# A change to a kernel

A Trainium2 kernel in Tile. Each change is traced through the code before it is run; then its result is given, and at the end why.

## The inputs

From the reference program:

~~~python
D_MODEL = 2048
BATCH = 1
SEQ = 256
DEPTH = 1
CHUNK = 64
MIX_W = D_MODEL // 2
N_BRANCH = 3
LRU_W = MIX_W
LRU_BLOCKS = 16
LRU_BW = LRU_W // LRU_BLOCKS
CONV_W = 4
LRU_C = 8.0
ATT_HEADS = 8
ATT_HD = MIX_W // ATT_HEADS
ATT_LEFT_CHUNKS = 8
ATT_BAND = (ATT_LEFT_CHUNKS + 1) * CHUNK
MAX_REL = 128
N_REL = 2 * MAX_REL + 1
SSM_W = MIX_W
SSM_GROUP = 16
SSM_G = SSM_W // SSM_GROUP
SSM_P = 64
FFN_HIDDEN = -(-8 * D_MODEL // (3 * 256)) * 256
IN_SPLITS = [LRU_W, LRU_W, MIX_W, MIX_W, MIX_W, SSM_W]
IN_W = sum(IN_SPLITS) + N_BRANCH * D_MODEL
NORM_EPS = 1e-6
MASK_VALUE = -1e30
kernel_name = "hybrid_gated_lru_chunkattn_s5_encoder"
~~~

The reference program's inputs, by name, type and shape:

~~~text
x: float32 [1, 256, 2048]
norm_mix_g: float32 [1, 2048]
w_in: float32 [1, 2048, 12288]
gate_bias: float32 [1, 3, 2048]
lru_conv_w: float32 [1, 4, 1024]
lru_conv_b: float32 [1, 1024]
lru_wa: float32 [1, 16, 64, 64]
lru_ba: float32 [1, 1024]
lru_wx: float32 [1, 16, 64, 64]
lru_bx: float32 [1, 1024]
lru_lambda: float32 [1, 1024]
attn_rel_bias: float32 [1, 8, 257]
ssm_a_re: float32 [1, 64, 64]
ssm_a_im: float32 [1, 64, 64]
ssm_b_re: float32 [1, 64, 64, 16]
ssm_b_im: float32 [1, 64, 64, 16]
ssm_c_re: float32 [1, 64, 16, 64]
ssm_c_im: float32 [1, 64, 16, 64]
ssm_d: float32 [1, 1024]
ssm_log_step: float32 [1, 64]
ssm_w_glu: float32 [1, 1024, 2048]
w_branch: float32 [1, 3, 1024, 2048]
w_out: float32 [1, 2048, 2048]
norm_ffn_g: float32 [1, 2048]
w_ffn_gate: float32 [1, 2048, 5632]
w_ffn_up: float32 [1, 2048, 5632]
w_ffn_down: float32 [1, 5632, 2048]
norm_final_g: float32 [2048]
~~~

## The kernel

This version passes the check below.

~~~python
import math
from contextlib import ExitStack
import numpy as np
import concourse.bass as bass
import concourse.tile as tile
from concourse import mybir
from concourse._compat import with_exitstack
F32 = mybir.dt.float32
F32R = mybir.dt.float32r
BF16 = mybir.dt.bfloat16
I32 = mybir.dt.int32
AF = mybir.ActivationFunctionType
ALU = mybir.AluOpType
AX = mybir.AxisListType
P = 128
S = 256
D = 2048
KT = D // P
MW = 1024
HID = 5632
NH = 8
EPS = 1e-6
MASK = -1e30
UK = 2
PRIO = 400
LOOK = 2
HOLD = 2
HBUF = 7
BUDGET = 1.45
WARM = 10
MAGIC = 12582912.0
LOG2E = 1.4426950408889634
LN2_HI = 0.693359375
LN2_LO = -2.12194440e-4
TWO_PI = 2.0 * math.pi
PI_C1 = 6.28125
PI_C2 = float(np.array([np.float32(TWO_PI - PI_C1).view(np.uint32) & np.uint32(0xFFFFF000)], np.uint32).view(np.float32)[0])
PI_C3 = float(TWO_PI - PI_C1 - PI_C2)
SIN_S = 6.283185005187988
RB_EXT = 384
C_ID = 0
C_IOTA = 128
C_BM = 384
C_CM = 386
C_HPI = 390
C_TINY = 391
C_N = 392
R_G2, R_CW, R_CB, R_BA, R_BX, R_LAM, R_D = 0, 16, 48, 56, 64, 72, 80
R_N = 88
@with_exitstack
def trunk(
    ctx: ExitStack, tc: tile.TileContext,
    x, norm_mix_g, w_in, gate_bias, lru_conv_w, lru_conv_b, lru_wa, lru_ba, lru_wx, lru_bx,
    lru_lambda, attn_rel_bias, ssm_a_re, ssm_a_im, ssm_b_re, ssm_b_im, ssm_c_re, ssm_c_im,
    ssm_d, ssm_log_step, ssm_w_glu, w_branch, w_out, norm_ffn_g, w_ffn_gate, w_ffn_up,
    w_ffn_down, norm_final_g, consts, out,
):
    nc = tc.nc
    vec, act, pe = nc.vector, nc.scalar, nc.tensor
    x, out, w_in, w_glu, w_out = x[0], out[0], w_in[0], ssm_w_glu[0], w_out[0]
    w_gate, w_up, w_down = w_ffn_gate[0], w_ffn_up[0], w_ffn_down[0]
    const = ctx.enter_context(tc.tile_pool(name="const", bufs=1))
    wp = ctx.enter_context(tc.tile_pool(name="wp", bufs=3))
    big = ctx.enter_context(tc.tile_pool(name="big", bufs=1))
    tp = ctx.enter_context(tc.tile_pool(name="tp", bufs=2))
    pm = ctx.enter_context(tc.tile_pool(name="pm", bufs=4, space=bass.MemoryType.PSUM))
    ps = ctx.enter_context(tc.tile_pool(name="ps", bufs=4, space=bass.MemoryType.PSUM))
    def sm(name):
        return ps.tile([P, 512], F32, tag="sm", name=name)
    xa = big.tile([P, 2, D], F32, tag="A", name="xa")
    cst = const.tile([P, C_N], F32, name="cst")
    g1r = const.tile([KT, P], F32, name="g1r")
    with tc.high_priority(offset=2 * PRIO):
        nc.sync.dma_start(cst[:, :P], consts[:, :P])
        nc.sync.dma_start(g1r, norm_mix_g[0].rearrange("(k p) -> k p", p=P))
    warm = tp.tile([P, 512], BF16, tag="t", name="warm")
    wsc = const.tile([P, 1], F32, name="wsc")
    nc.gpsimd.memset(warm, 0.0)
    nc.gpsimd.memset(wsc, 1.0)
    act.activation(wsc, wsc, AF.Sqrt)
    wps = sm("warm_ps")
    for _ in range(WARM):
        pe.matmul(wps, warm[:, :P], warm, start=True, stop=True)
    ident = cst[:, C_ID:C_ID + P]
    iota = cst[:, C_IOTA:C_IOTA + S]
    g1 = const.tile([P, KT], F32, name="g1")
    with tc.high_priority(offset=2 * PRIO):
        tps = sm("g1_ps")
        pe.transpose(tps[:, :KT], g1r, ident[:KT, :KT])
        vec.tensor_copy(g1, tps[:, :KT])
    prm = const.tile([P, R_N], F32, name="prm")
    def load_params():
        act.dma_start(cst[:, P:], consts[:, P:])
        prm_r = const.tile([P, P], F32, name="prm_r")
        act.dma_start(prm_r[R_G2:R_G2 + 16], norm_ffn_g[0].rearrange("(k p) -> k p", p=P))
        act.dma_start(prm_r[R_CW:R_CW + 32], lru_conv_w[0].rearrange("c (k p) -> (c k) p", p=P))
        for r0, src in ((R_CB, lru_conv_b), (R_BA, lru_ba), (R_BX, lru_bx), (R_LAM, lru_lambda), (R_D, ssm_d)):
            act.dma_start(prm_r[r0:r0 + 8], src[0].rearrange("(k p) -> k p", p=P))
        tps = sm("prm_ps")
        pe.transpose(tps[:, :R_N], prm_r[:R_N, :], ident[:R_N, :R_N])
        vec.tensor_copy(prm, tps[:, :R_N])
    def split(dst_hi, dst_lo, src, scale=None):
        if scale is None:
            act.copy(dst_hi, src)
            vec.tensor_sub(dst_lo, src, dst_hi.bitcast(F32))
        else:
            act.activation(dst_hi, src, AF.Identity, scale=scale)
            vec.scalar_tensor_tensor(dst_lo, src, scale, dst_hi.bitcast(F32), ALU.mult, ALU.subtract)
    def rstd_of(dst, ss, scr):
        v, t = scr[:, 0:2], scr[:, 2:4]
        vec.tensor_scalar(v, ss, 1.0 / D, EPS, ALU.mult, ALU.add)
        act.activation(t, v, AF.Sqrt)
        vec.reciprocal(dst, t)
        vec.tensor_mul(t, dst, dst)
        vec.tensor_mul(t, t, v)
        vec.tensor_scalar(t, t, -0.5, 1.5, ALU.mult, ALU.add)
        vec.tensor_mul(dst, dst, t)
    def expacc(dst, src, pool, tag):
        n = src.shape[-1]
        xc, kf, r = (pool.tile([P, n], F32, tag=f"{tag}{i}", name=f"{tag}{i}") for i in range(3))
        ki = pool.tile([P, n], I32, tag=f"{tag}3", name=f"{tag}3")
        vec.tensor_scalar(xc, src, -104.0, 89.0, ALU.max, ALU.min)
        vec.tensor_scalar(kf, xc, LOG2E, MAGIC, ALU.mult, ALU.add)
        vec.tensor_scalar(kf, kf, MAGIC, None, ALU.subtract)
        vec.scalar_tensor_tensor(r, kf, -LN2_HI, xc, ALU.mult, ALU.add)
        vec.scalar_tensor_tensor(r, kf, -LN2_LO, r, ALU.mult, ALU.add)
        vec.tensor_scalar(ki, kf, 127.0, 0.0, ALU.add, ALU.max)
        vec.tensor_scalar(ki, ki, 23, None, ALU.logical_shift_left)
        vec.tensor_scalar(xc, r, 1.0 / 5040, None, ALU.mult)
        for c in (720, 120, 24, 6, 2, 1):
            vec.scalar_tensor_tensor(xc, xc, 1.0 / c, r, ALU.add, ALU.mult)
        vec.tensor_scalar(xc, xc, 1.0, None, ALU.add)
        vec.tensor_mul(dst, xc, ki.bitcast(F32))
    steps = []
    def add_job(src, kt, c0, body, pre=None):
        for k0 in range(0, kt, UK):
            steps.append((src, k0, c0, body, kt, pre if k0 == 0 else None))
    def load_unit(st, idx):
        src, k0, c0, _, _, _ = st
        raw = wp.tile([P, UK, 512], F32, tag="raw", name="raw", bufs=3)
        if idx > 1:
            nc.sync.dma_start(
                raw, src[k0 * P:(k0 + UK) * P, c0:c0 + 512].rearrange("(k p) n -> p k n", p=P))
        parts = []
        for kk in range(UK):
            if idx <= 1:
                nc.sync.dma_start(raw[:, kk, :], src[(k0 + kk) * P:(k0 + kk + 1) * P, c0:c0 + 512])
            if idx in place:
                hi, lo = place[idx](kk)
            else:
                hi = wp.tile([P, 512], F32R, tag="hi", name="hi", bufs=HBUF)
                lo = wp.tile([P, 512], F32R, tag="lo", name="lo", bufs=HBUF)
            split(hi, lo, raw[:, kk, :])
            parts.append((hi, lo))
        return parts
    def as_body(get_x, evac):
        acc = {}
        def body(k0, kt, parts):
            xh, xl = get_x()
            if k0 == 0:
                for h in range(2):
                    acc[h] = pm.tile([P, 512], F32, tag="mm", name="mm")
            for kk, (hi, lo) in enumerate(parts):
                k = k0 + kk
                for h in range(2):
                    hs = slice(h * P, (h + 1) * P)
                    pe.matmul(acc[h], xh[:, k, hs], hi, start=k == 0, stop=False)
                    pe.matmul(acc[h], xh[:, k, hs], lo, start=False, stop=False)
                    pe.matmul(acc[h], xl[:, k, hs], hi, start=False, stop=k == kt - 1)
            if k0 + UK == kt:
                evac(acc)
        return body
    state = {"loaded": 0, "done": 0}
    queue, deferred = [], []
    on_load, on_step, place = {}, {}, {}
    def run_steps(bg, budget):
        while state["done"] < len(steps):
            while state["loaded"] < min(len(steps), state["done"] + LOOK + 1):
                with tc.high_priority(offset=PRIO):
                    if state["loaded"] in on_load:
                        on_load[state["loaded"]]()
                    queue.append(load_unit(steps[state["loaded"]], state["loaded"]))
                state["loaded"] += 1
            src, k0, c0, body, kt, pre = steps[state["done"]]
            if pre is not None:
                pre()
            if state["done"] in on_step:
                on_step[state["done"]]()
            parts = queue.pop(0)
            late = deferred[:]
            deferred.clear()
            body(k0, kt, parts)
            for fn in late:
                fn()
            state["done"] += 1
            bg(budget)
    xth = big.tile([P, KT, S], F32R, tag="TH", name="xth")
    xtl = big.tile([P, KT, S], F32R, tag="TL", name="xtl")
    def transpose_tokens(src, kt0, name):
        t = sm(name)
        for i in range(2):
            for h in range(2):
                pe.transpose(t[:, i * S + h * P:i * S + (h + 1) * P], src(h, kt0 + i), ident)
        return t
    def load_x(c):
        nc.sync.dma_start(
            xa[:, :, c * 256:(c + 1) * 256],
            x[:, c * 256:(c + 1) * 256].rearrange("(h p) d -> p h d", p=P),
        )
    def prep_x(c):
        with tc.high_priority(offset=PRIO):
            t = transpose_tokens(lambda h, k: xa[:, h, k * P:(k + 1) * P], 2 * c, "xt_ps")
            for i in range(2):
                k = 2 * c + i
                split(xth[:, k, :], xtl[:, k, :], t[:, i * S:(i + 1) * S], g1[:, k:k + 1])
    mix = ctx.enter_context(ExitStack())
    mx = mix.enter_context(tc.tile_pool(name="mx", bufs=1))
    ss = const.tile([P, 2], F32, name="ss")
    scr = const.tile([P, 4], F32, name="scr")
    rstd = const.tile([P, 2], F32, name="rstd")
    ssx = const.tile([P, 2, 2], F32, name="ssx")
    def x_square(i):
        h, q = divmod(i, 2)
        junk = mx.tile([P, MW], F32, tag=f"y{i % 2}", name="junk")
        act.activation(junk, xa[:, h, q * MW:(q + 1) * MW], AF.Square, accum_out=ssx[:, h, q:q + 1])
        if i == 3:
            vec.tensor_reduce(ss, ssx, AX.X, ALU.add)
            rstd_of(rstd, ss, scr)
    u = mx.tile([P, NH, 2, P], F32, name="u")
    yt = {}
    O_LX, O_LG, O_Q, O_K, O_V, O_U, O_G = 0, 1024, 2048, 3072, 4096, 5120, 6144
    ready = set()
    def proj_job(off, evac, pre=None):
        add_job(w_in, KT, off, as_body(lambda: (xth, xtl), evac), pre)
    def fm_evac(name, dst):
        def evac(acc):
            t = tp.tile([P, 2, 512], F32, tag="t", name="tm")
            for h in range(2):
                act.activation(t[:, h, :], acc[h], AF.Identity, scale=rstd[:, h:h + 1])
            def late():
                for m in (0, 2):
                    tt = transpose_tokens(lambda h, k: t[:, h, k * P:(k + 1) * P], m, "fm_ps")
                    vec.tensor_copy(dst(m), tt.rearrange("p (k s) -> p k s", k=2))
                ready.add(name)
            deferred.append(late)
        return evac
    for hf in range(2):
        def evac_u(acc, hf=hf):
            for h in range(2):
                act.activation(u[:, 4 * hf:4 * hf + 4, h, :], acc[h].rearrange("p (a b) -> p a b", b=P),
                               AF.Identity, scale=rstd[:, h:h + 1])
            ready.add(f"u{hf}")
        proj_job(O_U + hf * 512, evac_u)
    lru = {}
    def lru_tiles(hf):
        def pre():
            xp = mx.tile([P, 4, S + 3], F32, tag="m4", name="xp", bufs=5)
            vec.memset(xp[:, :, 0:3], 0.0)
            lru[hf] = [xp, None]
        return pre
    def gate_tile(hf):
        def pre():
            lru[hf][1] = mx.tile([P, 4, S + 3], F32, tag="m4", name="gt", bufs=5)
        return pre
    for hf in range(2):
        proj_job(O_LX + hf * 512, fm_evac(f"lx{hf}", lambda m, hf=hf: lru[hf][0][:, m:m + 2, 3:]), lru_tiles(hf))
        proj_job(O_LG + hf * 512, fm_evac(f"lg{hf}", lambda m, hf=hf: lru[hf][1][:, m:m + 2, :S]), gate_tile(hf))
    merged = {}
    gb = {}
    def gate_jobs(br):
        def pre():
            if br == 0:
                merged[0] = big.tile([P, 2, D], F32, tag="B", name="merged")
                gb[br] = merged[0]
            else:
                gb[br] = big.tile([P, 2, D], F32, tag="A", name=f"gb{br}")
            act.dma_start(gb[br][:, 0, :], gate_bias[0, br].partition_broadcast(P))
        for n in range(4):
            cs = slice(n * 512, (n + 1) * 512)
            def evac(acc, cs=cs):
                g = gb[br]
                for h in (1, 0):
                    vec.scalar_tensor_tensor(g[:, h, cs], acc[h], rstd[:, h:h + 1], g[:, 0, cs], ALU.mult, ALU.add)
                    act.activation(g[:, h, cs], g[:, h, cs], AF.Tanh, scale=0.5)
            proj_job(O_G + br * D + n * 512, evac, pre if n == 0 else None)
    def branch_jobs(br, need):
        for n in range(4):
            cs = slice(n * 512, (n + 1) * 512)
            pre = (lambda: drain(need)) if n == 0 else None
            get = lambda: yt[br]
            if br == 2:
                tg = {}
                def evac_glu(acc, tg=tg):
                    t = tp.tile([P, 2, 512], F32, tag="t", name="tg")
                    for h in range(2):
                        act.activation(t[:, h, :], acc[h], AF.Tanh, scale=0.5)
                    tg[0] = t
                add_job(w_glu, NH, n * 512, as_body(get, evac_glu), pre)
                pre = None
            def evac(acc, n=n, cs=cs, tg=tg if br == 2 else None):
                g, m = gb[br], merged[0]
                for h in range(2):
                    if br == 0:
                        vec.scalar_tensor_tensor(m[:, h, cs], m[:, h, cs], 1.0, acc[h], ALU.add, ALU.mult)
                    elif br == 1:
                        vec.scalar_tensor_tensor(g[:, h, cs], g[:, h, cs], 1.0, acc[h], ALU.add, ALU.mult)
                        vec.tensor_add(m[:, h, cs], m[:, h, cs], g[:, h, cs])
                    else:
                        t = tg[0]
                        vec.scalar_tensor_tensor(t[:, h, :], t[:, h, :], 1.0, acc[h], ALU.add, ALU.mult)
                        vec.scalar_tensor_tensor(t[:, h, :], g[:, h, cs], 1.0, t[:, h, :], ALU.add, ALU.mult)
                        vec.scalar_tensor_tensor(m[:, h, cs], t[:, h, :], 0.5, m[:, h, cs], ALU.mult, ALU.add)
                if br == 2:
                    deferred.append(lambda: merged_transposes(n))
            add_job(w_branch[0, br], NH, n * 512, as_body(get, evac), pre)
    mt = {}
    def merged_transposes(n):
        if n == 0:
            mt[0] = (big.tile([P, KT, S], F32R, tag="TH", name="mth"), big.tile([P, KT, S], F32R, tag="TL", name="mtl"))
        mh, ml = mt[0]
        for k0 in (4 * n, 4 * n + 2):
            t = transpose_tokens(lambda h, k: merged[0][:, h, k * P:(k + 1) * P], k0, "mt_ps")
            v = t.rearrange("p (k s) -> p k s", k=2)
            split(mh[:, k0:k0 + 2, :], ml[:, k0:k0 + 2, :], v)
    gate_jobs(0)
    branch_jobs(0, "lru")
    qkv = {}
    def qkv_tile(nm, hf):
        def pre():
            if nm == "v":
                qkv[nm, hf] = mx.tile([P, 2, 512], F32, tag="m4", name="v", bufs=5)
            else:
                qkv[nm, hf] = mx.tile([P, 4, S], F32, tag="m4", name=nm, bufs=5)
        return pre
    for hf in range(2):
        for nm, off in (("q", O_Q), ("k", O_K)):
            proj_job(off + hf * 512, fm_evac(f"{nm}{hf}", lambda m, hf=hf, nm=nm: qkv[nm, hf][:, m:m + 2, :]),
                     qkv_tile(nm, hf))
        def evac_v(acc, hf=hf):
            for h in range(2):
                act.activation(qkv["v", hf][:, h, :], acc[h], AF.Identity, scale=rstd[:, h:h + 1])
            ready.add(f"v{hf}")
        proj_job(O_V + hf * 512, evac_v, qkv_tile("v", hf))
    gate_jobs(1)
    branch_jobs(1, "att")
    gate_jobs(2)
    branch_jobs(2, "s5")
    def gen_lru():
        lam = prm[:, R_LAM:R_LAM + 8]
        lp = const.tile([P, 9, 8], F32, name="lp")
        ab, e, s, s2, pl, sp2, sp4n, hba, hbx = (lp[:, i, :] for i in range(9))
        vec.scalar_tensor_tensor(ab, lam, -1.0, lam, ALU.mult, ALU.min)
        expacc(e, ab, const, "ea")
        vec.tensor_scalar(s, e, 2.0, None, ALU.add)
        vec.reciprocal(s, s)
        vec.tensor_mul(s, s, e)
        vec.tensor_mul(s2, s, s)
        vec.tensor_scalar(pl, s2, 1.0 / 15, None, ALU.mult)
        for c in (13, 11, 9, 7, 5, 3):
            vec.scalar_tensor_tensor(pl, pl, 1.0 / c, s2, ALU.add, ALU.mult)
        vec.scalar_tensor_tensor(pl, pl, 1.0, s, ALU.add, ALU.mult)
        vec.tensor_scalar(ab, lam, -1.0, 0.0, ALU.mult, ALU.max)
        vec.scalar_tensor_tensor(pl, pl, 2.0, ab, ALU.mult, ALU.add)
        vec.tensor_scalar(sp2, pl, 2.0, None, ALU.mult)
        vec.tensor_scalar(sp4n, pl, -4.0, None, ALU.mult)
        vec.tensor_scalar(hba, prm[:, R_BA:R_BA + 8], 0.5, None, ALU.mult)
        vec.tensor_scalar(hbx, prm[:, R_BX:R_BX + 8], 0.5, None, ALU.mult)
        yield 3.0
        for hf in range(2):
            while not (f"lx{hf}" in ready and f"lg{hf}" in ready):
                yield None
            if hf == 0:
                yt[0] = tuple(mx.tile([P, NH, S], F32R, tag=f"y{i}", name=f"ya{i}") for i in range(2))
                lt = big.tile([P, 4, 4, S], F32, tag="A", name="lt")
            xp, gt = lru[hf]
            bd = mx.tile([P, 2, 4, P], F32, tag="bd", name="bd")
            vec.memset(bd, 0.0)
            for i, w in enumerate((lru_wa, lru_wx)):
                for e in range(2):
                    act.dma_start(
                        bd[64 * e:64 * e + 64, i, :, 64 * e:64 * e + 64],
                        w[0].rearrange("(j e) k n -> e k j n", e=2)[e, :, 4 * hf:4 * hf + 4])
            gt = gt[:, :, :S]
            xc = mx.tile([P, 4, S + 3], F32, tag="m4", name="xc", bufs=5)[:, :, :S]
            t1, t2, t3, t4 = (lt[:, i] for i in range(4))
            for m in range(4):
                j = 4 * hf + m
                def col(r):
                    return prm[:, r + j:r + j + 1]
                vec.tensor_scalar(xc[:, m, :], xp[:, m, 0:S], col(R_CW), col(R_CB), ALU.mult, ALU.add)
                for c in range(1, 4):
                    vec.scalar_tensor_tensor(xc[:, m, :], xp[:, m, c:c + S], col(R_CW + 8 * c), xc[:, m, :],
                                             ALU.mult, ALU.add)
                yield 1.5
            yield -0.1
            for m in range(4):
                j = 4 * hf + m
                pr = sm("lru_ps")
                pe.matmul(pr[:, :S], bd[:, 0, m, :], xc[:, m, :], start=True, stop=True)
                pe.matmul(pr[:, S:], bd[:, 1, m, :], xc[:, m, :], start=True, stop=True)
                act.activation(t1[:, m, :], pr[:, :S], AF.Tanh, bias=hba[:, j:j + 1], scale=0.5)
                act.activation(t2[:, m, :], pr[:, S:], AF.Tanh, bias=hbx[:, j:j + 1], scale=0.5)
                yield 0.2
            yield 0.0
            for m in range(4):
                j = 4 * hf + m
                act.activation(t3[:, m, :], t1[:, m, :], AF.Exp, bias=sp4n[:, j:j + 1], scale=sp4n[:, j:j + 1])
                act.activation(t1[:, m, :], t1[:, m, :], AF.Tanh, bias=sp2[:, j:j + 1], scale=sp2[:, j:j + 1])
            vec.tensor_scalar(t3, t3, 0.5, 0.5, ALU.mult, ALU.add)
            vec.scalar_tensor_tensor(t4, t1, 1.0, t3, ALU.add, ALU.mult)
            yield 1.7
            vec.scalar_tensor_tensor(t3, t4, 2.0, t3, ALU.subtract, ALU.mult)
            vec.tensor_mul(t1, t1, t3)
            yield 2.2
            vec.scalar_tensor_tensor(t4, t1, 1.0, t1, ALU.add, ALU.mult)
            vec.tensor_scalar(t1, t1, 2.0, 1.0, ALU.mult, ALU.add)
            for m in (0, 2):
                act.activation(t4[:, m:m + 2], t4[:, m:m + 2], AF.Sqrt, bias=cst[:, C_TINY:C_TINY + 1], scale=-1.0)
            yield 1.7
            vec.memset(t1[:, :, 0:1], 0.0)
            vec.scalar_tensor_tensor(t2, t2, 1.0, xc, ALU.add, ALU.mult)
            for m in (0, 2):
                act.activation(gt[:, m:m + 2], gt[:, m:m + 2], AF.Gelu_apprx_tanh)
            vec.tensor_mul(t2, t2, t4)
            yield 2.2
            fl = lambda t: t.rearrange("p a b -> p (a b)")
            vec.tensor_tensor_scan(fl(t3), fl(t1), fl(t2), 0.0, ALU.mult, ALU.add)
            vec.tensor_mul(t3, t3, gt)
            yield 2.2
            for m in (0, 2):
                ms = slice(4 * hf + m, 4 * hf + m + 2)
                split(yt[0][0][:, ms, :], yt[0][1][:, ms, :], t3[:, m:m + 2])
            yield 1.1
    def gen_att():
        while "k0" not in ready:
            yield None
        rbs = mx.tile([NH, RB_EXT], F32, tag="pt", name="rbs", bufs=2)
        act.dma_start(rbs[:, :257], attn_rel_bias[0])
        vec.tensor_copy(rbs[:, 257:], rbs[:, 256:257].to_broadcast([NH, RB_EXT - 257]))
        scratch = tc.dram_tile([NH, RB_EXT], F32, name="rb_scratch")
        act.dma_start(scratch, rbs)
        yield 1.0
        first = True
        for hf in range(2):
            while not all(f"{n}{hf}" in ready for n in "qkv"):
                yield None
            if first:
                yt[1] = tuple(mx.tile([P, NH, S], F32R, tag=f"y{i}", name=f"yb{i}") for i in range(2))
                first = False
            q, k, v = (qkv[n, hf] for n in "qkv")
            bt = mx.tile([P, 2, 4, P], F32, tag="bd", name="bt")
            for i in range(2):
                a = scratch[4 * hf:4 * hf + 4, 1 + P * i:2 + P * i]
                act.dma_start(bt[:, i], bass.AP(tensor=a.tensor, offset=a.offset, ap=[[1, P], [RB_EXT, 4], [1, P]]))
            vec.memset(bt[0:64, 0, :, 0:64], MASK)
            for pr in range(2):
                s = mx.tile([P, 2, 384], F32, tag="s", name="s", bufs=2)
                st = mx.tile([P, 3, 2, 2], F32, tag="st", name="st", bufs=2)
                for i in range(2):
                    m = 2 * pr + i
                    h = 4 * hf + m
                    sp = sm("sc_ps")
                    pe.matmul(sp[:, 0:P], q[:, m, 0:P], k[:, m, 0:P], start=True, stop=True)
                    pe.matmul(sp[:, P:3 * P], q[:, m, P:], k[:, m, :], start=True, stop=True)
                    sv = sp[:, :384].rearrange("p (a b) -> p a b", a=3)
                    dv = s[:, i, :].rearrange("p (a b) -> p a b", a=3)
                    b0 = bt[:, 0, m, ::-1].unsqueeze(1).to_broadcast([P, 2, P])
                    sc = P ** -0.5
                    vec.scalar_tensor_tensor(dv[:, 0::2, :], sv[:, 0::2, :], sc, b0, ALU.mult, ALU.add)
                    vec.scalar_tensor_tensor(dv[:, 1, :], sv[:, 1, :], sc, bt[:, 1, m, ::-1], ALU.mult, ALU.add)
                yield 1.1
                vec.tensor_reduce(st[:, 0, 0, :], s[:, :, 0:P], AX.X, ALU.max)
                vec.tensor_reduce(st[:, 0, 1, :], s[:, :, P:], AX.X, ALU.max)
                vec.tensor_scalar(st[:, 0], st[:, 0], -1.0, None, ALU.mult)
                for i in range(2):
                    for w, cs in ((0, slice(0, P)), (1, slice(P, 384))):
                        act.activation(s[:, i, cs], s[:, i, cs], AF.Exp, bias=st[:, 0, w, i:i + 1],
                                       accum_out=st[:, 1, w, i:i + 1])
                vec.reciprocal(st[:, 2], st[:, 1])
                yield 0.6
                for i in range(2):
                    for w, cs in ((0, slice(0, P)), (1, slice(P, 384))):
                        vec.tensor_scalar(s[:, i, cs], s[:, i, cs], st[:, 2, w, i:i + 1], None, ALU.mult)
                yield -0.7
                pts = []
                for i in range(2):
                    tps = sm("pt_ps")
                    for b in range(3):
                        pe.transpose(tps[:, b * P:(b + 1) * P], s[:, i, b * P:(b + 1) * P], ident)
                    pt = mx.tile([P, 384], F32, tag="pt", name="pt", bufs=2)
                    act.copy(pt, tps[:, :384])
                    pts.append(pt)
                yield -0.1
                for i in range(2):
                    m = 2 * pr + i
                    h = 4 * hf + m
                    pt = pts[i]
                    op = sm("o_ps")
                    vs = slice(m * P, (m + 1) * P)
                    pe.matmul(op[:, 0:P], v[:, 0, vs], pt[:, 0:P], start=True, stop=True)
                    pe.matmul(op[:, P:S], v[:, 0, vs], pt[:, P:2 * P], start=True, stop=False)
                    pe.matmul(op[:, P:S], v[:, 1, vs], pt[:, 2 * P:], start=False, stop=True)
                    split(yt[1][0][:, h, :], yt[1][1][:, h, :], op[:, :S])
                yield 0.7
    def gen_s5():
        rows = mx.tile([32, 3, P], F32, tag="s", name="s5rows", bufs=2)
        act.dma_start(rows[:, 0, :], ssm_a_re[0].rearrange("(j g) p -> j (g p)", g=2))
        act.dma_start(rows[:, 1, :], ssm_a_im[0].rearrange("(j g) p -> j (g p)", g=2))
        lsr = mx.tile([32, 2], F32, name="s5ls")
        act.dma_start(lsr, ssm_log_step[0].rearrange("(j g) -> j g", g=2))
        br = mx.tile([P, 2, 32, 16], F32, tag="y0", name="s5b")
        for i, w in enumerate((ssm_b_re, ssm_b_im)):
            act.dma_start(br[:, i], w[0].rearrange("g p h -> (g p) h").rearrange("(j q) h -> q j h", q=P))
        vec.tensor_copy(rows[:, 2, :].rearrange("j (g p) -> j g p", g=2), lsr.unsqueeze(2).to_broadcast([32, 2, 64]))
        tps = sm("s5p_ps")
        for i in range(3):
            pe.transpose(tps[:, 32 * i:32 * i + 32], rows[:, i, :], ident[:32, :32])
        sp = mx.tile([P, 12, 32], F32, name="s5par")
        a_re, a_im, ls, mag, f, cre, cim, w0, w1, w2, w3, w4 = (sp[:, i, :] for i in range(12))
        vec.tensor_copy(sp[:, 0:3, :], tps[:, :96].rearrange("p (a b) -> p a b", a=3))
        expacc(ls, ls, const, "eb")
        yield 1.5
        vec.tensor_mul(w0, a_re, ls)
        expacc(mag, w0, const, "eb")
        vec.tensor_mul(w0, a_im, ls)
        vec.tensor_scalar(w1, w0, 1.0 / TWO_PI, MAGIC, ALU.mult, ALU.add)
        vec.tensor_scalar(w1, w1, MAGIC, None, ALU.subtract)
        for c in (PI_C1, PI_C2, PI_C3):
            vec.scalar_tensor_tensor(w0, w1, -c, w0, ALU.mult, ALU.add)
        vec.tensor_scalar(f, w0, 1.0 / TWO_PI, None, ALU.mult)
        vec.tensor_scalar(w1, f, MAGIC, None, ALU.add)
        vec.scalar_tensor_tensor(f, w1, MAGIC, f, ALU.subtract, ALU.subtract)
        vec.tensor_scalar(f, f, -1.0, None, ALU.mult)
        hpi = cst[:, C_HPI:C_HPI + 1]
        act.activation(w1, f, AF.Abs)
        act.activation(w0, f, AF.Sin, scale=SIN_S)
        act.activation(w1, w1, AF.Sin, bias=hpi, scale=-SIN_S)
        yield 2.5
        vec.tensor_mul(w0, w0, mag)
        vec.tensor_mul(w1, w1, mag)
        vec.tensor_scalar(w1, w1, 1.0, None, ALU.subtract)
        vec.tensor_mul(w2, a_re, a_re)
        vec.tensor_mul(w3, a_im, a_im)
        vec.tensor_add(w2, w2, w3)
        vec.reciprocal(w2, w2)
        vec.tensor_mul(w3, w1, a_re)
        vec.tensor_mul(w4, w0, a_im)
        vec.tensor_add(w3, w3, w4)
        vec.tensor_mul(cre, w3, w2)
        vec.tensor_mul(w3, w0, a_re)
        vec.tensor_mul(w4, w1, a_im)
        vec.tensor_sub(w3, w3, w4)
        vec.tensor_mul(cim, w3, w2)
        yield 1.5
        bb = mx.tile([P, 2, 32, 16], F32, name="s5bb")
        bt = mx.tile([P, 2, 32, 16], F32, tag="y1", name="s5bt")
        cb = [c.unsqueeze(2).to_broadcast([P, 32, 16]) for c in (cre, cim)]
        vec.tensor_mul(bb[:, 0], br[:, 0], cb[0])
        vec.tensor_mul(bt[:, 0], br[:, 1], cb[1])
        vec.tensor_sub(bb[:, 0], bb[:, 0], bt[:, 0])
        yield 1.8
        vec.tensor_mul(bb[:, 1], br[:, 1], cb[0])
        vec.tensor_mul(bt[:, 1], br[:, 0], cb[1])
        vec.tensor_add(bb[:, 1], bb[:, 1], bt[:, 1])
        yield 1.8
        pend = []
        for b in range(8):
            while f"u{b // 4}" not in ready:
                yield None
            cr = mx.tile([P, 2, 64], F32, tag="cr", name="cr", bufs=2)
            for i, w in enumerate((ssm_c_re, ssm_c_im)):
                act.dma_start(cr[:, i, :], w[0].rearrange("g h p -> (g h) p")[b * P:(b + 1) * P])
            bx = mx.tile([P, 2, 4, 2, 16], F32, tag="bx", name="bx")
            cx = mx.tile([P, 2, 2, 64], F32, tag="pt", name="cx", bufs=2)
            bm = cst[:, C_BM:C_BM + 2].unsqueeze(1).unsqueeze(3).to_broadcast([P, 4, 2, 16])
            cm = cst[:, C_CM:C_CM + 4].rearrange("p (a b) -> p a b", a=2).unsqueeze(3).to_broadcast([P, 2, 2, 64])
            for i in range(2):
                vec.tensor_mul(bx[:, i], bb[:, i, 4 * b:4 * b + 4, :].unsqueeze(2).to_broadcast([P, 4, 2, 16]), bm)
            vec.tensor_mul(cx, cr.unsqueeze(2).to_broadcast([P, 2, 2, 64]), cm)
            yield -0.9
            tpb, tpu = sm("s5b_ps"), sm("s5u_ps")
            for i in range(2):
                pe.transpose(tpb[:, i * P:(i + 1) * P], bx[:, i].rearrange("p a b c -> p (a b c)"), ident)
                pe.transpose(tpb[:, (2 + i) * P:(3 + i) * P], cx[:, i].rearrange("p a b -> p (a b)"), ident)
                pe.transpose(tpu[:, i * P:(i + 1) * P], u[:, b, i, :], ident)
            ct = mx.tile([P, 2, P], F32, tag="ct", name="ct")
            uf = mx.tile([P, S], F32, tag="uf", name="uf")
            bu = mx.tile([P, 2, 2, S], F32R, tag="sA", name="bu")
            act.copy(ct, tpb[:, S:].rearrange("p (a b) -> p a b", a=2))
            act.copy(uf, tpu[:, :S])
            split(bu[:, 0, 0], bu[:, 1, 0], tpb[:, :S])
            split(bu[:, 0, 1], bu[:, 1, 1], tpu[:, :S])
            yield -0.7
            bc = mx.tile([P, 4, 2, S], F32R, tag="bc", name="bc")
            buf = bu.bitcast(F32)
            for jj in range(4):
                r = slice(32 * jj, 32 * jj + 32)
                for k in range(3):
                    d = slice(32 * k, 32 * k + 32)
                    if k == 0:
                        act.copy(bc[d, jj], buf[r, 0])
                    else:
                        act.copy(bc[d, jj, 0], buf[r, k // 2, 0])
                        act.copy(bc[d, jj, 1], buf[r, k % 2, 1])
                if jj % 2 == 1:
                    yield 0.0 if jj == 1 else -0.1
            yb = u[:, b].rearrange("p a b -> p (a b)")
            for sb in range(2):
                j0 = 4 * b + 2 * sb
                q = mx.tile([P, 2, S], F32, tag="sq", name="sq")
                w = mx.tile([P, 2, S], F32, tag="sw", name="sw")
                cs_, sn = (mx.tile([P, 2, S], F32, tag=f"tab{i}", name=f"tab{i}") for i in range(2))
                for i in range(2):
                    act.activation(q[:, i, :], iota, AF.Identity, scale=f[:, j0 + i:j0 + i + 1])
                vec.tensor_scalar(w, q, MAGIC, None, ALU.add)
                vec.scalar_tensor_tensor(q, w, MAGIC, q, ALU.subtract, ALU.subtract)
                act.activation(w, q, AF.Abs)
                act.activation(sn, q, AF.Sin, scale=-SIN_S)
                act.activation(cs_, w, AF.Sin, bias=hpi, scale=-SIN_S)
                pr, pi = sm("bu_re"), sm("bu_im")
                for i in range(2):
                    jj = 2 * sb + i
                    pe.matmul(pr[:, i * S:(i + 1) * S], bc[:96, jj, 0, :P], bc[:96, jj, 1, :], start=True, stop=True)
                    pe.matmul(pi[:, i * S:(i + 1) * S], bc[:96, jj, 0, P:], bc[:96, jj, 1, :], start=True, stop=True)
                yield -1.4
                if pend:
                    pend.pop()()
                    yield 0.3
                ma, mb = (mx.tile([P, 2, 2, S], F32, tag=t, name=t) for t in ("sA", "sB"))
                m1, m2, m3, m4 = ma[:, 0], ma[:, 1], mb[:, 0], mb[:, 1]
                prv, piv = (t.rearrange("p (a b) -> p a b", a=2) for t in (pr, pi))
                vec.tensor_mul(m1, cs_, prv)
                vec.tensor_mul(m4, sn, prv)
                vec.tensor_mul(m2, sn, piv)
                vec.tensor_mul(m3, cs_, piv)
                yield 2.4
                vec.tensor_add(m1, m1, m2)
                vec.tensor_sub(m3, m3, m4)
                for i in range(2):
                    mg = mag[:, j0 + i:j0 + i + 1].to_broadcast([P, S])
                    vec.tensor_tensor_scan(m2[:, i, :], mg, m1[:, i, :], 0.0, ALU.mult, ALU.add)
                    vec.tensor_tensor_scan(m4[:, i, :], mg, m3[:, i, :], 0.0, ALU.mult, ALU.add)
                yield 2.4
                vec.tensor_mul(m1, cs_, m2)
                vec.tensor_mul(m3, sn, m4)
                vec.tensor_sub(m1, m1, m3)
                yield 1.8
                vec.tensor_mul(m2, sn, m2)
                vec.tensor_mul(m4, cs_, m4)
                vec.tensor_add(m2, m2, m4)
                def out_part(b=b, sb=sb, m1=m1, m2=m2, ct=ct, uf=uf, yb=yb):
                    yp = sm("y_ps")
                    for i in range(2):
                        jj = 2 * sb + i
                        rs = slice(32 * jj, 32 * jj + 32)
                        pe.matmul(yp[rs, :S], ct[:, 0, rs], m1[:, i, :], start=True, stop=False)
                        pe.matmul(yp[rs, :S], ct[:, 1, rs], m2[:, i, :], start=False, stop=True)
                    rr = slice(64 * sb, 64 * sb + 64)
                    vec.scalar_tensor_tensor(yb[rr], uf[rr], prm[rr, R_D + b:R_D + b + 1], yp[rr, :S],
                                             ALU.mult, ALU.add)
                pend.append(out_part)
                yield 1.8
                if sb == 1:
                    yield -0.1
                    pend.pop()()
                    yield 0.3
    def gen_yc():
        uf = u.rearrange("p a h b -> p (a h b)")
        act.activation(uf, uf, AF.Gelu_apprx_tanh)
        yt[2] = tuple(mx.tile([P, NH, S], F32R, tag=f"y{i}", name=f"yc{i}") for i in range(2))
        for hf in range(2):
            hs = slice(4 * hf, 4 * hf + 4)
            split(yt[2][0][:, hs, :], yt[2][1][:, hs, :], u[:, hs].rearrange("p a h b -> p a (h b)"))
            yield 1.1
    bgs = {"lru": gen_lru(), "att": gen_att(), "s5": gen_s5()}
    credit = [0.0]
    held_back = {}
    def bg_mix(budget):
        if state["done"] < 10:
            return
        credit[0] = min(credit[0] + budget, 4.0)
        while credit[0] > 0:
            for name in ("lru", "att", "s5"):
                if name not in bgs or held_back.get(name, 0) > state["done"]:
                    continue
                c = next(bgs[name], "end")
                if c == "end":
                    del bgs[name]
                    continue
                if c is None or c < 0:
                    held_back[name] = state["done"] + (1 if c is None else HOLD)
                if c is not None:
                    credit[0] -= abs(c)
                    break
            else:
                return
    def drain(name):
        if name in bgs:
            for _ in bgs[name]:
                pass
            del bgs[name]
        if name == "s5":
            for _ in gen_yc():
                pass
    for c in range(8):
        on_load[c] = lambda c=c: load_x(c)
        on_step[c] = lambda c=c: prep_x(c)
    def norm_and_params():
        prep_x(7)
        for i in range(4):
            x_square(i)
        load_params()
    on_step[7] = norm_and_params
    run_steps(bg_mix, BUDGET)
    mix.close()
    fp = ctx.enter_context(tc.tile_pool(name="fp", bufs=1))
    x2 = big.tile([P, 2, D], F32, tag="A", name="x2")
    act.dma_start(x2, x.rearrange("(h p) d -> p h d", p=P))
    h2h = fp.tile([P, KT, S], F32R, tag="h2h", name="h2h")
    h2l = fp.tile([P, KT, S], F32R, tag="h2l", name="h2l")
    ss4 = const.tile([P, 2, 4], F32, name="ss4")
    rstd2 = const.tile([P, 2], F32, name="rstd2")
    for n in range(4):
        cs = slice(n * 512, (n + 1) * 512)
        def evac(acc, n=n, cs=cs):
            for h in range(2):
                vec.scalar_tensor_tensor(x2[:, h, cs], acc[h], 0.5, x2[:, h, cs], ALU.mult, ALU.add)
            def late():
                for k0 in (4 * n, 4 * n + 2):
                    t = transpose_tokens(lambda h, k: x2[:, h, k * P:(k + 1) * P], k0, "h2_ps")
                    for i in range(2):
                        split(h2h[:, k0 + i, :], h2l[:, k0 + i, :], t[:, i * S:(i + 1) * S],
                              prm[:, R_G2 + k0 + i:R_G2 + k0 + i + 1])
            deferred.append(late)
            sq = tp.tile([P, 2, 512], F32, tag="t", name="sq")
            for h in range(2):
                act.activation(sq[:, h, :], x2[:, h, cs], AF.Square, accum_out=ss4[:, h, n:n + 1])
            if n == 3:
                vec.tensor_reduce(ss, ss4, AX.X, ALU.add)
                rstd_of(rstd2, ss, scr)
        add_job(w_out, KT, n * 512, as_body(lambda: mt[0], evac))
    gf = big.tile([P, 2, D], F32, tag="B", name="gf")
    act.dma_start(gf[:, 0, :], norm_final_g.partition_broadcast(P))
    sq3 = const.tile([P, 2, 4], F32, name="sq3")
    at = {}
    parts = ((0, 6), (6, 11))
    def ffn_up(part, n, n0):
        sg = {}
        def evac_gate(acc):
            t = fp.tile([P, 2, 512], F32, tag="sg", name="sg", bufs=2)
            for h in range(2):
                act.activation(t[:, h, :], acc[h], AF.Silu, scale=rstd2[:, h:h + 1])
            sg[0] = t
        def evac_up(acc):
            if n == n0:
                at[part] = tuple(fp.tile([P, 24, S], F32R, tag=f"at{i}", name=f"at{i}") for i in range(2))
            t = sg[0]
            for h in range(2):
                vec.scalar_tensor_tensor(t[:, h, :], acc[h], rstd2[:, h:h + 1], t[:, h, :], ALU.mult, ALU.mult)
            kb = 4 * (n - n0)
            def late():
                for k0 in (0, 2):
                    tt = transpose_tokens(lambda h, k: t[:, h, k * P:(k + 1) * P], k0, "at_ps")
                    v = tt.rearrange("p (k s) -> p k s", k=2)
                    split(at[part][0][:, kb + k0:kb + k0 + 2, :], at[part][1][:, kb + k0:kb + k0 + 2, :], v)
            deferred.append(late)
        add_job(w_gate, KT, n * 512, as_body(lambda: (h2h, h2l), evac_gate))
        add_job(w_up, KT, n * 512, as_body(lambda: (h2h, h2l), evac_up))
    for part, (n0, n1) in enumerate(parts):
        for n in range(n0, n1):
            ffn_up(part, n, n0)
        for c in range(4):
            cs = slice(c * 512, (c + 1) * 512)
            src, kt = w_down[n0 * 512:n1 * 512], 4 * (n1 - n0)
            if part == 1 and c == 3:
                break
            def evac(acc, part=part, c=c, cs=cs):
                for h in range(2):
                    vec.tensor_add(x2[:, h, cs], x2[:, h, cs], acc[h])
                    if part == 1:
                        sq = tp.tile([P, 2, 512], F32, tag="t", name="sq")
                        act.activation(sq[:, 0, :], x2[:, h, cs], AF.Square, accum_out=sq3[:, h, c:c + 1])
                        vec.tensor_mul(x2[:, h, cs], x2[:, h, cs], gf[:, 0, cs])
                        if c == 2:
                            vec.tensor_reduce(sq3[:, h, 3:4], sq3[:, h, 0:3], AX.X, ALU.add)
                            vec.tensor_scalar(sq3[:, h, 3:4], sq3[:, h, 3:4], 1.0 / D, EPS, ALU.mult, ALU.add)
            add_job(src, kt, c * 512, as_body(lambda part=part: at[part], evac))
    rstd3 = const.tile([P, 2], F32, name="rstd3")
    scr3 = const.tile([P, 2, 3], F32, name="scr3")
    held = []
    n_res = 8 // UK
    base = len(steps)
    def resident(i, kk):
        q = i // n_res
        if i % n_res == 0 and kk == 0:
            pool, tags = ((big, ("TH", "TL")), (fp, ("h2h", "h2l")))[q]
            held.append(tuple(pool.tile([P, 8, 512], F32R, tag=t, name="res") for t in tags))
        return tuple(t[:, (i % n_res) * UK + kk, :] for t in held[q])
    for i in range(2 * n_res):
        place[base + i] = lambda kk, i=i: resident(i, kk)
    units = []
    cs = slice(1536, 2048)
    def finish(h, acc):
        xv = x2[:, h, cs]
        vec.tensor_add(xv, xv, acc)
        sq = tp.tile([P, 2, 512], F32, tag="t", name="sq")
        v, t, w = (scr3[:, h, i:i + 1] for i in range(3))
        act.activation(sq[:, 0, :], xv, AF.Square, accum_out=v)
        r = rstd3[:, h:h + 1]
        fin = tp.tile([P, 512], F32, tag="t", name="fin")
        vec.tensor_mul(fin, xv, gf[:, 0, cs])
        vec.tensor_scalar(v, v, 1.0 / D, sq3[:, h, 3:4], ALU.mult, ALU.add)
        act.activation(t, v, AF.Sqrt)
        vec.reciprocal(r, t)
        vec.scalar_tensor_tensor(w, r, v, r, ALU.mult, ALU.mult)
        vec.tensor_scalar(w, w, -0.5, 1.5, ALU.mult, ALU.add)
        vec.tensor_mul(r, r, w)
        o = out[h * P:(h + 1) * P, :]
        for que, xs, c0, n in ((nc.sync, x2[:, h, :512], 0, 512), (act, x2[:, h, 1024:1536], 1024, 512),
                               (nc.sync, x2[:, h, 512:1024], 512, 512), (act, fin, 1536, 512)):
            if que is act:
                act.activation(xs, xs, AF.Identity, scale=r)
            else:
                vec.tensor_scalar(xs, xs, r, None, ALU.mult)
            que.dma_start(o[:, c0:c0 + n], xs)
    def last_body(k0, kt, parts):
        ah, al = at[1]
        n0 = len(units)
        units.extend(parts)
        todo = [(0, k) for k in range(n0, len(units))]
        if len(units) == kt:
            todo += [(1, k) for k in range(kt)]
        for h, k in todo:
            if k == 0:
                last_acc[h] = pm.tile([P, 512], F32, tag="mm", name="mm")
            hi, lo = units[k]
            hs = slice(h * P, (h + 1) * P)
            pe.matmul(last_acc[h], ah[:, k, hs], hi, start=k == 0, stop=False)
            pe.matmul(last_acc[h], ah[:, k, hs], lo, start=False, stop=False)
            pe.matmul(last_acc[h], al[:, k, hs], hi, start=False, stop=k == kt - 1)
            if k == kt - 1:
                finish(h, last_acc[h])
    last_acc = {}
    add_job(src, kt, 1536, last_body, lambda: act.activation(wsc, cst[:, C_HPI:C_HPI + 1], AF.Sqrt))
    run_steps(lambda b: None, 0.0)
_INS = ["x", "norm_mix_g", "w_in", "gate_bias", "lru_conv_w", "lru_conv_b", "lru_wa", "lru_ba", "lru_wx", "lru_bx",
        "lru_lambda", "attn_rel_bias", "ssm_a_re", "ssm_a_im", "ssm_b_re", "ssm_b_im", "ssm_c_re", "ssm_c_im",
        "ssm_d", "ssm_log_step", "ssm_w_glu", "w_branch", "w_out", "norm_ffn_g", "w_ffn_gate", "w_ffn_up",
        "w_ffn_down", "norm_final_g"]
def _consts():
    c = np.zeros((P, C_N), np.float32)
    c[:, C_ID:C_ID + P] = np.eye(P, dtype=np.float32)
    c[:, C_IOTA:C_IOTA + S] = np.arange(S, dtype=np.float32) - S // 2
    p = np.arange(P)
    for g in range(2):
        c[:, C_BM + g] = p // 64 == g
        c[:, C_CM + g] = (p // 16) % 2 == g
        c[:, C_CM + 2 + g] = -((p // 16) % 2 == g).astype(np.float32)
    c[:, C_HPI] = math.pi / 2
    c[:, C_TINY] = 1e-34
    return c
def kernel(**inputs):
    import concourse.bacc as _bacc
    import concourse.tile as _tile
    from concourse.bass_utils import run_bass_kernel_spmd as _run
    nc = _bacc.Bacc("TRN2", target_bir_lowering=False, num_devices=1)
    arrays, args = {}, []
    for name in _INS + ["consts"]:
        a = _consts() if name == "consts" else np.ascontiguousarray(inputs[name])
        arrays[f"in_{name}"] = a
        args.append(nc.dram_tensor(f"in_{name}", a.shape, mybir.dt.from_np(a.dtype), kind="ExternalInput").ap())
    args.append(nc.dram_tensor("out_0", (1, S, D), F32, kind="ExternalOutput").ap())
    with _tile.TileContext(nc, schedule_with_timeline_sim=True) as tc:
        trunk(tc, *args)
    r = _run(nc, [arrays], core_ids=[0])
    return r.results[0]["out_0"]
~~~

## The check

Each version is built for the chip and then run in the instruction-level simulator with its race detector on. The run must end, and the outputs must be finite and agree with the reference within bounds. A version can fail by a data race, a semaphore race, a deadlock, NaN or inf, wrong values, a read of memory that it has not written, or a refusal by the build. The simulator fills memory that was never written with NaN and refuses most reads of bytes that still belong to an earlier tile. Tile gives a tile its slot at its first write; tiles of one tag take their slots in the order in which the code first writes them, while other ready work may be reordered; a deadlock over slots is found when the kernel is built. The race detector takes semaphore waits and drains, with what follows from them, as order. Queue order serves between TensorE's matmuls and transposes, except in the row-tile case below; on another engine it does not order a compute instruction's write after an earlier compute instruction's read, whatever the distance. It also counts as data races, when nothing orders them, two engines on one PSUM bank and 32-partition quadrant, reads included; two matmuls from different row tiles of one tiling mode into one bank and quadrant; and two Pool instructions in which different Q7 cores both read or both write the same 16 partitions, the cores being counted from each operand's start partition. A wait on an engine's compute instruction covers its earlier compute instructions. Most reads of SBUF or PSUM bytes last written under another tensor's name are refused, padding included.

## Change 1, to the kernel above

~~~diff
--- before.py
+++ after.py
@@ -563,7 +563,6 @@
         vec.tensor_mul(bt[:, 1], br[:, 0], cb[1])
         vec.tensor_add(bb[:, 1], bb[:, 1], bt[:, 1])
         yield 1.8
-        pend = []
         for b in range(8):
             while f"u{b // 4}" not in ready:
                 yield None
@@ -585,7 +584,7 @@
                 pe.transpose(tpu[:, i * P:(i + 1) * P], u[:, b, i, :], ident)
             ct = mx.tile([P, 2, P], F32, tag="ct", name="ct")
             uf = mx.tile([P, S], F32, tag="uf", name="uf")
-            bu = mx.tile([P, 2, 2, S], F32R, tag="sA", name="bu")
+            bu = mx.tile([P, 2, 2, S], F32R, tag="sA", name="bu", bufs=2)
             act.copy(ct, tpb[:, S:].rearrange("p (a b) -> p a b", a=2))
             act.copy(uf, tpu[:, :S])
             split(bu[:, 0, 0], bu[:, 1, 0], tpb[:, :S])
@@ -605,6 +604,7 @@
                 if jj % 2 == 1:
                     yield 0.0 if jj == 1 else -0.1
             yb = u[:, b].rearrange("p a b -> p (a b)")
+            ys = []
             for sb in range(2):
                 j0 = 4 * b + 2 * sb
                 q = mx.tile([P, 2, S], F32, tag="sq", name="sq")
@@ -623,10 +623,8 @@
                     pe.matmul(pr[:, i * S:(i + 1) * S], bc[:96, jj, 0, :P], bc[:96, jj, 1, :], start=True, stop=True)
                     pe.matmul(pi[:, i * S:(i + 1) * S], bc[:96, jj, 0, P:], bc[:96, jj, 1, :], start=True, stop=True)
                 yield -1.4
-                if pend:
-                    pend.pop()()
-                    yield 0.3
-                ma, mb = (mx.tile([P, 2, 2, S], F32, tag=t, name=t) for t in ("sA", "sB"))
+                ma = mx.tile([P, 2, 2, S], F32, tag="sA", name="sA", bufs=2)
+                mb = mx.tile([P, 2, 2, S], F32, tag="sB", name="sB")
                 m1, m2, m3, m4 = ma[:, 0], ma[:, 1], mb[:, 0], mb[:, 1]
                 prv, piv = (t.rearrange("p (a b) -> p a b", a=2) for t in (pr, pi))
                 vec.tensor_mul(m1, cs_, prv)
@@ -648,22 +646,17 @@
                 vec.tensor_mul(m2, sn, m2)
                 vec.tensor_mul(m4, cs_, m4)
                 vec.tensor_add(m2, m2, m4)
-                def out_part(b=b, sb=sb, m1=m1, m2=m2, ct=ct, uf=uf, yb=yb):
-                    yp = sm("y_ps")
-                    for i in range(2):
-                        jj = 2 * sb + i
-                        rs = slice(32 * jj, 32 * jj + 32)
-                        pe.matmul(yp[rs, :S], ct[:, 0, rs], m1[:, i, :], start=True, stop=False)
-                        pe.matmul(yp[rs, :S], ct[:, 1, rs], m2[:, i, :], start=False, stop=True)
-                    rr = slice(64 * sb, 64 * sb + 64)
-                    vec.scalar_tensor_tensor(yb[rr], uf[rr], prm[rr, R_D + b:R_D + b + 1], yp[rr, :S],
-                                             ALU.mult, ALU.add)
-                pend.append(out_part)
+                ys.append((m1, m2))
                 yield 1.8
-                if sb == 1:
-                    yield -0.1
-                    pend.pop()()
-                    yield 0.3
+            yield -0.1
+            yp = sm("y_ps")
+            for part in range(2):
+                for jj in range(4):
+                    rs = slice(32 * jj, 32 * jj + 32)
+                    pe.matmul(yp[rs, :S], ct[:, part, rs], ys[jj // 2][part][:, jj % 2, :],
+                              start=part == 0, stop=part == 1)
+            vec.scalar_tensor_tensor(yb, uf, prm[:, R_D + b:R_D + b + 1], yp[:, :S], ALU.mult, ALU.add)
+            yield 0.3
     def gen_yc():
         uf = u.rearrange("p a h b -> p (a h b)")
         act.activation(uf, uf, AF.Gelu_apprx_tanh)
~~~

### Trace

1. Hunks in order.
   - `pend = []` is removed.
   - `bu` keeps tag `sA`, with `bufs=2`.
   - `ys = []` is added per `b`.
   - The mid-body `if pend:` pop and its `yield 0.3` go. `ma` is split from `mb`: `ma` uses `sA` with `bufs=2`, `mb` uses `sB` with the pool's one buffer.
   - `out_part` goes. `ys.append((m1, m2))` replaces it. After the `sb` loop one `yp` PSUM tile takes eight matmuls with `part` outer and `jj` inner, and one 128-partition `scalar_tensor_tensor` writes `yb`.

2. Slots of `sA`. For b=0, `bu` takes slot 0, `ma(0,0)` slot 1, and `ma(0,1)` slot 0 once `bu`'s last readers, the `act.copy(bc[d, ...], buf[...])` lines, are done. Those copies precede it in the code. `bu(1)` needs `ma(0,0)` released; its last readers are the `yp` matmuls, written before `bu(1)`. `ma(1,0)` then follows `ma(0,1)`. At b=4 and b=7 the three tiles per trip only alternate the slot parity. No circular wait arises on this tag.

3. Are the values the same? For jj=0..3, `ys[jj // 2][part][:, jj % 2, :]` gives m1/m2 of sb 0,0,1,1 with i=0,1,0,1. The old text had `jj = 2 * sb + i`, so the mapping matches. `ct[:, part, rs]` pairs part 0 with m1 and part 1 with m2, as before. `mb` is reused for sb=1, but `ys` holds only views of `ma`.

4. Does `start=part == 0` on jj=1 wipe jj=0's sum? The outputs are partitions 0-31, 32-63, 64-95 and 96-127 of one bank. The Trainium skill's PSUM page states that `first_mm` clears the 2 KiB bank only over the 32-partition quadrants written, so four open groups in four quadrants are independent. K is 128 in all eight, hence one row tile. Accumulation survives.

5. Final vector op: `uf` is [128,256] in SBUF, `yp[:, :S]` is the sole PSUM tensor, and the scalar is a [P,1] column of `prm`. `yb` is `u[:, b]`, whose earlier readers were the `tpu` transposes. All start at partition 0. `ct` and `uf` have one buffer each, but their next writes come in the next `b` trip, after these reads in code order. The operands are legal, and Tile derives the waits from the accesses.

6. Removed yields: `pend` was empty at every sb=0 because sb=1 popped its own entry. Only one 0.3 per `b` vanishes, so the interleaving of `lru`, `att` and `s5` shifts slightly. `cx` shares `pt` with the attention tiles; both sides hold for `HOLD` = 2 steps and attention is polled before S5, so the `pt` readers written after the hold come before later `tpb` transposes. `pr` and `pi` no longer stay live beside a `y_ps`, which eases the four `sm` slots. No new slot cycle appears.

7. Space: `sA` grows from one to two slots of 2*2*256*4 = 4096 B. The total needs adding up in bytes per partition, with slots rounded to 32 B.
   - const: `cst` 1568, `g1r` 512, `wsc` 32, `g1` 64, `prm` 352, `prm_r` 512, `ss`/`scr`/`rstd`/`ssx` 128, `lp` 288, `ea0-3` 128, `eb0-3` 512, and `ss4`/`rstd2`/`sq3`/`rstd3`/`scr3` 160. Sum 4256.
   - wp: `raw` 3*4096 = 12288, `hi` 7*2048 = 14336, `lo` 14336. Sum 40960.
   - big: A, B, TH and TL at 16384 each. Sum 65536.
   - tp: `t` 2*4096 = 8192.
   - These four pools hold 118944.

8. The `mx` pool, open at the same time:
   - `y0`+`y1` 16384, `u` 8192 → 24576.
   - `m4`: 4*259*4 = 4144, rounded to 4160, times 5 = 20800 → 45376.
   - `bd` 4096 → 49472. `pt` 2*1536 → 52544. `s` 2*3072 → 58688. `st` 2*64 → 58816.
   - `s5ls` 32 → 58848. `s5par` 1536 → 60384. `s5bb` 4096 → 64480.
   - `cr` 2*512 → 65504. `bx` 1024 → 66528. `ct` 1024 → 67552. `uf` 1024 → 68576.
   - old `sA` 4096 → 72672. `bc` 4*2*256*4 = 8192 → 80864.
   - `sq` and `sw` 4096 → 84960. `tab0`, `tab1` 4096 → 89056. `sB` 4096 → 93152.
   
   Old total: 118944 + 93152 = 212096. New total: 216192.

9. Which limit applies? The Trainium skill's SBUF page gives 224 KiB active per partition on trn2, less 16 KiB of DMA-descriptor scratch, about 208 KiB usable, i.e. 212992 B. The old sum leaves 896 B, so it fits. The new sum exceeds the limit by 3200 B. Could rounding explain this away? Dropping the `m4` rounding saves 80 B, and the small const tiles save under 200 B; neither reaches 3200.

10. Can anything else give the bytes back? `mx` closes only after `run_steps(bg_mix, BUDGET)`, and the other four pools live in `ctx`, so all are open together. The `fp` phase holds 2*16384 + 2*4096 + 2*24576 = 90112, less than `mx`, so it is not the peak. `sB` stays at one buffer and no tag is removed in exchange. The overflow stands on the printed shapes.

11. Weighing: indices, quadrants, slot order and operands all close. The extra 4096 B in `mx` does not fit the 896 B spare, and this is met on every schedule, when pool space is assigned and before anything runs. The forecast is a refusal by the build for lack of SBUF. The remaining doubt is whether the usable limit is exactly the stated approximate figure.

Verdict before the run: the build refuses it (chance of passing: 7 in 100).

### Result

The version was refused by the build.

~~~text
ValueError: Not enough space for pool "mx" with 94.96875 kb per partition, max_allocated=0 in MemoryType.SB. There was 91.6875 kb per partition left
  Pool allocated at kernel.py:217
  line 867, in kernel: trunk(tc, *args)
~~~

## Trying a fix

Steps 8 and 9 found this: the 94.96875 kb for "mx" is 97248 B, step 8's 93152 plus the second `sA` slot; 91.6875 kb left is 93888, so 3360 B are missing. The second `ma` needs an existing slot: `bc`, last read before `ma` at `sb=1`.

~~~diff
--- before.py
+++ after.py
@@ -585,5 +585,5 @@
             ct = mx.tile([P, 2, P], F32, tag="ct", name="ct")
             uf = mx.tile([P, S], F32, tag="uf", name="uf")
-            bu = mx.tile([P, 2, 2, S], F32R, tag="sA", name="bu", bufs=2)
+            bu = mx.tile([P, 2, 2, S], F32R, tag="sA", name="bu")
             act.copy(ct, tpb[:, S:].rearrange("p (a b) -> p a b", a=2))
             act.copy(uf, tpu[:, :S])
@@ -624,5 +624,5 @@
                     pe.matmul(pi[:, i * S:(i + 1) * S], bc[:96, jj, 0, P:], bc[:96, jj, 1, :], start=True, stop=True)
                 yield -1.4
-                ma = mx.tile([P, 2, 2, S], F32, tag="sA", name="sA", bufs=2)
+                ma = mx.tile([P, 2, 2, S], F32, tag=("sA", "bc")[sb], name="sA")
                 mb = mx.tile([P, 2, 2, S], F32, tag="sB", name="sB")
                 m1, m2, m3, m4 = ma[:, 0], ma[:, 1], mb[:, 0], mb[:, 1]
~~~

The pool returns to 93152 B, 736 below the 93888 left. At `sb=1`, `ma` follows the last matmuls that read `bc`; the next `bu` and `bc` follow the `yp` matmuls, so each slot wait points to earlier code. The reused bytes are written before they are read: `ma` fully, `bc` on its 96 rows. The risk is a second fault in the four interleaved accumulation groups of `yp`, which the refusal hid; step 4's quadrant argument makes that unlikely. Chance of passing: 88 in 100.

The patched version passed the check.

The run confirms that `mx` fits and that the four interleaved groups of `yp` keep their sums; the patched version was not run on a chip. The patch cures the fault. It gives up the second `sA` slot: the first `ma` again waits for the copies that read `bu`, the next `bu` waits for the `yp` matmuls that read the first `ma`, as in step 2's order, and the next `bc` now also waits for those that read the second. Lowering `HBUF` to 6 would free as much in `wp`, but no run tried it.

## Why change 1 failed

The deciding rule is that pools open together must fit in one partition at once; the Trainium skill's SBUF page gives about 208 KiB usable. Before the change, the tag `sA` had a single slot: `out_part` consumed the first `ma` before the next one was written, so two were never needed at the same time. The change keeps both alive until `yp`.

On a chip. The build refuses this version, so no program exists and nothing reaches a chip.

The trace in hindsight. The forecast was right, for the right cause. Steps 7 to 9 decided it, and step 8's sum holds to the byte.

Step 9 is false in two counts, both from setting step 8's totals against exactly 212992 B. "The old sum leaves 896 B": the true spare is 736 B. "exceeds the limit by 3200 B": the true excess is 3360 B. Step 11 repeats "the 896 B spare".

With step 7's 118944 B for the other pools, the message implies a total of 212832 B, 160 B under that figure; nothing printed says where the 160 B go. The result leaves step 11's doubt about the exact limit open: the 160 B may lie in the limit or in the other pools. The patched version ran the merged `yp` matmuls, as steps 3 and 4 foresaw.

To carry over. When a change adds a buffer, a tag or a larger tile in a nearly full SBUF, sum every pool open at the same time in bytes, with `bufs` and slot rounding, and set the added bytes against the spare. Treat the usable figure of about 208 KiB as approximate: here the sum and the message differ from it by 160 B.
